# A change to a kernel

A Trainium2 kernel in raw Bass. Each change is traced through the code before it is run; then its result is given, and at the end why.

## The inputs

From the reference program:

~~~python
D_MODEL = 1024
BATCH = 1
SEQ = 512
DEPTH = 1
GRID_W = 64
CTX_LEN = 256
DN_HEADS = 4
DN_DK = 128
DN_DV = 128
DN_QK = DN_HEADS * DN_DK
DN_WIDTH = DN_HEADS * DN_DV
DN_CONV_DIM = 2 * DN_QK + DN_WIDTH
SHORT_CONV = 7
CHUNK = 64
CF_CH = 512
CF_K = 31
D_MIX = DN_WIDTH + CF_CH
OFF_Z = DN_CONV_DIM
OFF_BA = OFF_Z + DN_WIDTH
OFF_CF = OFF_BA + 4 * DN_HEADS
D_IN = OFF_CF + 2 * CF_CH
N_EXPERTS = 64
TOP_K = 6
N_GROUPS = 8
TOPK_GROUPS = 4
D_EXPERT = 256
D_SHARED = 256
ROUTED_SCALE = 2.5
MOE_BLOCK = 128
EPS = 1e-6
DEPTH_2 = 2
HEAD_DIM = 64
D_MIX_2 = D_MODEL
N_GH = 4
GROUP_W = N_GH * HEAD_DIM
IDX_HEADS = 8
IDX_DIM = 64
TOPK_MAX = 256
RET_THETA = 10000.0
GLA_DK = HEAD_DIM // 2
GLA_RANK = 16
GLA_TAU = 16.0
DIFF_DK = HEAD_DIM // 2
ROPE_THETA = 500000.0
ROPE_FRAC = 4
D_FF = 4 * D_MODEL
Q_BLOCK = 128
NEG_INF = -1e30
IN_COLS = sum(IN_SPLITS)
_drawn_inputs = setup_inputs
def setup_inputs(seed=0):
    out = dict(first_inputs(seed))
    for name, value in second_inputs(seed + 1).items():
        if name != "x":
            out[name + "_2"] = value
    return out
def setup_inputs(seed=0):
    import zlib
    import numpy as np
    out = dict(_drawn_inputs(seed))
    spreads = {}
    factors = {'c_ctx': 3.892,
     'dn_norm_g': 2.672,
     'cf_ln_g': 2.974,
     'cf_ln_b': 3.465,
     'attn_pre_g_2': 2.794,
     'attn_post_g_2': 5.723,
     'mlp_pre_g_2': 5.631,
     'mlp_post_g_2': 5.83,
     'gla_ba_2': 5.307,
     'lam_q1_2': 5.341,
     'lam_k1_2': 4.022,
     'lam_q2_2': 8.0,
     'lam_k2_2': 6.051,
     'head_norm_g_2': 5.362}
    for name, (base, spread) in spreads.items():
        noise = np.random.default_rng([zlib.crc32(name.encode()), seed]).standard_normal(out[name].shape)
        drawn = base * np.exp(spread * noise) if base else spread * noise
        out[name] = jnp.asarray(drawn.astype(out[name].dtype))
    for name, factor in factors.items():
        out[name] = (out[name] * factor).astype(out[name].dtype)
    return out
~~~

## The kernel

This version passes the check below. Parts that the changes do not touch are left out, as marked.

~~~python
from contextlib import ExitStack
import math
import numpy as np
import concourse.bass as bass
from concourse import mybir
F32 = mybir.dt.float32
I32 = mybir.dt.int32
U32 = mybir.dt.uint32
ACT = mybir.ActivationFunctionType
ALU = mybir.AluOpType
AX = mybir.AxisListType
P = 128
T = 512
NT = T // P
# ... lines 15 to 30 left out
        self.sem = nc.alloc_semaphore(name)
        ctx.sems.append(self.sem)
        self.n = self.base = 0
    def up(self, by=1):
        self.n += by
        return by
    def mark(self):
        self.base = self.n
    def at(self, k):
        return self.base + k
# ... lines 41 to 43 left out
        self.turned, self.copied = Signal(ctx, nc, name + "_turned"), Signal(ctx, nc, name + "_copied")
# ... lines 45 to 60 left out
        self.bank, self.ones, self.out = bank, ones, out
# ... lines 62 to 79 left out
    def dve(self):
        dve = self.nc.vector
        n, w, cond, out, landed, value = self.begin()
        dve.wait_ge(landed.sem, value)
        if n % 2 == 0 and n >= 4:
            dve.wait_ge(self.reduced.sem, n // 2 - 1)
        dve.tensor_scalar(out, w[:, 0, :], cond[:, 0:1], None, ALU.mult).then_inc(self.step.sem, self.step.up())
        for k in range(1, KD):
            dve.wait_ge(self.step.sem, self.step.n)
            signal = self.step if k < KD - 1 else self.scaled
            dve.scalar_tensor_tensor(out, w[:, k, :], cond[:, k:k + 1], out, ALU.mult, ALU.add).then_inc(signal.sem, signal.up())
# ... lines 91 to 134 left out
class RowModulation:
# ... lines 136 to 162 left out
    def act(self, bank):
# ... lines 164 to 168 left out
        act.activation(self.rows[n % 2][0:used, :], bank[0:used, 0:width], ACT.Copy).then_inc(self.copied.sem, self.copied.up())
# ... lines 170 to 177 left out
TA = NC_ + T
NTA = TA // P
# ... lines 180 to 216 left out
def mixers(nc, X, x_in, c, ctx_in, c_ctx, w_mod, b_mod, g_mix, w_in, w_out, conv_w, a_log, dt_bias, norm_g,
           cf_w, cf_b, cf_ln_g, cf_ln_b, c_2, mod_w_2, mod_later, consts):
    pe_, act_, dve_, pool_ = nc.tensor, nc.scalar, nc.vector, nc.gpsimd
    with Scope(nc) as ctx:
# ... lines 221 to 226 left out
        AR = sb("arena", KD * TA + H1 * TA + 2 * CBW + 2 * COW)
# ... lines 228 to 230 left out
        TOK = sb("tok", 2 * NTA * 512)
        Z = sb("z", NT * 512)
        CFO = sb("cf_o", 8 * T + NT * 512)
        SQ = sb("squares", 2 * TA)
# ... lines 235 to 237 left out
        VR, VC = SQ, sb("vcols", 2 * P)
        MC = sb("modcols", 32)
        S = sb("small", 512)
        NG, LG, LB = sb("norm_g", P), sb("ln_g", 512), sb("ln_b", 512)
        PS = ctx.enter_context(nc.psum_tensor("ps_a", [P, 8, 512], F32))
# ... lines 243 to 245 left out
        x3 = part(X, 0, NT * D, a=NT)
        c3 = part(Z, 0, NCT * D, a=NCT)
        xn = part(TOK, 0, NTA * D, a=NTA)
        hT = part(AR, 0, KD * TA, a=KD)
# ... lines 250 to 264 left out
        ms, rs = S[:, 0:8], S[:, 8:16]
# ... lines 266 to 288 left out
        before = [max([m for m in range(n) if slot_of[m] == slot_of[n]], default=None) for n in range(len(tiles))]
# ... lines 290 to 318 left out
        def loads_sp(sp):
            sp.dma_start(K[:, AK_ID:AK_TRI], consts[:, AK_ID:AK_TRI]).then_inc(ld_ident.sem, ld_ident.up(16))
            sp.dma_start(x3, x_in.rearrange("(t p) d -> p t d", p=P)).then_inc(ld_x.sem, ld_x.up(16))
# ... lines 322 to 346 left out
        def cond_act():
            act_.wait_ge(vec_cols.sem, 1)
            act_.activation(cse2, vb[:, CB2:CB2 + 8], ACT.Exp, scale=-1.0)
            act_.activation(cse, vc[:, V_C:V_C + 16], ACT.Exp, scale=-1.0).then_inc(silu_e.sem, silu_e.up())
# ... lines 351 to 375 left out
        def mod_act(ts):
            for t in ts:
                n = (MOD_SCALE + MOD_SHIFT).index(t)
                act_.wait_ge(mod_mm.sem, n + 1)
                act_.activation(MR[0:98, t * P:(t + 1) * P], PS[0:98, MOD_BANK[t], 0:P], ACT.Copy).then_inc(mod_rows.sem, mod_rows.up())
# ... lines 381 to 396 left out
        def shift_act():
            act_.wait_ge(mod_cols.sem, 2)
            act_.wait_ge(first_c.sem, 1)
            for k in range(KD):
                c_ = hT[:, k, 0:NC_]
                act_.activation(c_, c_, ACT.Identity, bias=mc[:, k, 1:2]).then_inc(c_shifted.sem, c_shifted.up())
# ... lines 403 to 417 left out
        def root_pool():
# ... lines 419 to 421 left out
            pool_.tensor_scalar(rs[:, 0:NTA], ms[:, 0:NTA], 1.0 / D, EPS, ALU.mult, ALU.add).then_inc(own_g.sem, own_g.up())
            pool_.wait_ge(own_g.sem, own_g.n)
            pool_.tensor_tensor(rs[:, 0:NTA], rs[:, 0:NTA], minus_half[:, 0:NTA], ALU.pow).then_inc(rs_s.sem, rs_s.up())
        def norm_c_act():
            act_.wait_ge(rs_s.sem, 1)
            for t in range(NCT):
                act_.activation(xn[:, t, :], c3[:, t, :], ACT.Copy, scale=rs[:, t:t + 1]).then_inc(c_norm.sem, c_norm.up())
        def norm_x_dve():
            dve_.wait_ge(rs_s.sem, 1)
            for t in range(NT):
                dve_.tensor_scalar(xn[:, NCT + t, :], x3[:, t, :], rs[:, NCT + t:NCT + t + 1], None, ALU.mult).then_inc(x_norm.sem, x_norm.up())
        def turned_act():
            for k in UNSCALED:
                bank = cturn.bank(act_)
                act_.activation(hT[:, k, 0:NC_], bank[:, 0:NC_], ACT.Copy).then_inc(cturn.copied.sem, cturn.copied.up())
        def turned_dve():
            for k in UNSCALED:
                bank = xturn.bank(dve_)
                dve_.tensor_copy(hT[:, k, NC_:TA], bank).then_inc(xturn.copied.sem, xturn.copied.up())
        def scaled_dve():
            dve_.wait_ge(mod_cols.sem, 1)
            for k in SCALED:
                bank = xturn.bank(dve_)
                dve_.tensor_scalar(hT[:, k, NC_:TA], bank, mc[:, 8 + k, 0:1], None, ALU.mult).then_inc(xturn.copied.sem, xturn.copied.up())
# ... lines 446 to 449 left out
        def scaled_act():
            act_.wait_ge(mod_cols.sem, 1)
            for k in SCALED:
                bank = cturn.bank(act_)
                act_.activation(hT[:, k, 0:NC_], bank[:, 0:NC_], ACT.Copy, scale=mc[:, 8 + k, 1:2]).then_inc(cturn.copied.sem, cturn.copied.up())
            act_.wait_ge(cturn.copied.sem, len(UNSCALED))
            for k in UNSCALED:
                c_ = hT[:, k, 0:NC_]
                act_.activation(c_, c_, ACT.Copy, scale=mc[:, 8 + k, 1:2]).then_inc(c_scaled.sem, c_scaled.up())
# ... lines 459 to 533 left out
        def proj_act():
# ... lines 535 to 544 left out
            act_.activation(first_bias, PS[:, BIAS_BANK, 0:2], ACT.Copy).then_inc(bias_ev.sem, bias_ev.up())
            act_.wait_ge(bias_ev.sem, 1)
            for n in range(12):
# ... lines 548 to 553 left out
                if n == 0:
                    act_.activation(x_to, x_from, ACT.Identity, bias=first_bias[:, 0:1]).then_inc(p_ev.sem, p_ev.up())
                    act_.activation(c_to, c_from, ACT.Identity, bias=first_bias[:, 1:2]).then_inc(p_ev.sem, p_ev.up())
                else:
                    act_.activation(x_to, x_from, ACT.Copy).then_inc(p_ev.sem, p_ev.up())
                    if n < 8:
                        act_.activation(c_to, c_from, ACT.Copy).then_inc(p_ev.sem, p_ev.up())
# ... lines 561 to 620 left out
        def ba_act():
            act_.wait_ge(ba_mm.sem, 1)
            act_.activation(BAR[0:80, :], PS[0:80, 0, 0:NC_], ACT.Copy).then_inc(ba_row.sem, ba_row.up())
        def ba_rows_act():
            act_.wait_ge(ba_rows.sem, 1)
            ba_s = S[:, 64:160].rearrange("p (s d c) -> p s d c", s=NTA, d=2)
            for half in range(2):
                src = PS[:, 1, half * P:half * P + 96].rearrange("p (j c) -> p j c", c=32)[:, :, 0:8]
                act_.activation(ba_s[:, half::2, 0, :], src, ACT.Copy).then_inc(ba_ev.sem, ba_ev.up())
            for step in range(NTA):
                t = TILE_AT[1][step]
                at = t % 2 * P + t // 2 * 32 + 8
                act_.activation(ba_s[:, step, 1, :], PS[:, 1, at:at + 8], ACT.Copy).then_inc(ba_ev.sem, ba_ev.up())
# ... lines 634 to 668 left out
        def l2_act():
            for n in range(2):
                for m in range(4 * n, 4 * n + 4):
                    act_.wait_ge(l_mm.sem, m + 1)
                    _, pieces, bank = vec_of(m)
                    for j, (a, b) in enumerate(pieces):
                        act_.activation(sqb[m][:, a:b], PS[:, bank + j, 0:b - a], ACT.Ln, bias=EPS).then_inc(l_ev.sem, l_ev.up())
                act_.wait_ge(l_ev.sem, l_ev.n)
                act_.activation(sq_all[n], sq_all[n], ACT.Exp, scale=-0.5,
                                bias=0.0 if n == 0 else -0.5 * float(np.log(P))).then_inc(l_rs.sem, l_rs.up())
# ... lines 679 to 683 left out
        def turned_kv_act():
            for t in range(NTA):
                for dst_ in (ktok, vtok):
                    bank = tturn.bank(act_)
                    act_.activation(dst_[:, t, :], bank, ACT.Copy).then_inc(tturn.copied.sem, tturn.copied.up())
# ... lines 689 to 755 left out
        def gates_act():
            act_.wait_ge(gs_in.sem, 2)
            act_.activation(beta, beta, ACT.Exp, scale=-1.0).then_inc(gs_e.sem, gs_e.up())
            act_.activation(tmp8, tmp8, ACT.Exp).then_inc(gs_e.sem, gs_e.up())
            act_.wait_ge(gs_e.sem, gs_e.n)
            act_.activation(tmp8, tmp8, ACT.Ln, bias=1.0).then_inc(gs_e.sem, gs_e.up())
# ... lines 762 to 981 left out
        def setup_act(s):
# ... lines 983 to 987 left out
            for d in range(2):
                for h in range(4):
                    act_.activation(dt[:, sq64(d, h)], PS[:, TB, sq64(d, h)], ACT.Relu, scale=-1.0, bias=scal(gc, s, d, h)).then_inc(r_relu.sem, r_relu.up())
            act_.wait_ge(r_relu.sem, r_relu.n)
            act_.activation(dt, dt, ACT.Exp, scale=-1.0).then_inc(dt_r.sem, dt_r.up())
# ... lines 993 to 996 left out
        def value_act(s, n):
            act_.wait_ge(vn_mm.sem, 2 * s + n + 1)
            act_.activation(vnew[n], PS[:, VB, :], ACT.Copy).then_inc(vn_ev.sem, vn_ev.up())
        def keys_act(s):
            act_.wait_ge(wk_mm.sem, s + 1)
            act_.activation(wt.rearrange("p (c w) -> p c w", c=2), PS[:, UB:UB + 2, :], ACT.Copy, scale=-1.0).then_inc(w_ev.sem, w_ev.up())
# ... lines 1003 to 1148 left out
        def cf_copy_act():
            for t in range(NT):
                b = cfturn.bank(act_)
                act_.activation(cft[:, t, :], b, ACT.Copy, accum_out=mu[:, t:t + 1]).then_inc(cfturn.copied.sem, cfturn.copied.up())
        def cf_square_act():
            act_.wait_ge(cf_sum.sem, 1)
            for t in range(NT):
                act_.activation(cc[:, t, :], cft[:, t, :], ACT.Square, bias=mu[:, t:t + 1], accum_out=vr[:, t:t + 1]).then_inc(cf_sq.sem, cf_sq.up())
        def cf_root_act():
            act_.wait_ge(cf_sq.sem, NT)
            act_.activation(vr, vr, ACT.Ln, scale=1.0 / 512, bias=EPS).then_inc(own_a.sem, own_a.up())
            act_.wait_ge(own_a.sem, own_a.n)
            act_.activation(vr, vr, ACT.Exp, scale=-0.5).then_inc(cf_rs.sem, cf_rs.up())
# ... lines 1162 to 1198 left out
        def heads_dve():
# ... lines 1200 to 1209 left out
            for t in range(NT):
                for half in range(2):
# ... lines 1212 to 1217 left out
                    dve_.tensor_tensor(x3[:, t, c_], x3[:, t, c_], tmp, ALU.add).then_inc(w_fin.sem, w_fin.up())
        def heads_out_act(k):
            turn = cturn_h if k >= 4 else dturn_h
            b = turn.bank(act_)
            act_.activation(heT[:, k, :], b, ACT.Copy).then_inc(turn.copied.sem, turn.copied.up())
# ... lines 1223 to 1400 left out
def moe(nc, X, mod, b_mod, g_ffn, router_w, router_bias, w_gate, w_up, w_down, s_gate, s_up, s_down,
        g_final, consts, XN, tile_src, tile_dst, tile_loaded, first_vectors, vectors_loaded, unit, kept, WK, y_low, y_high):
    pe_, act_, dve_, pool_ = nc.tensor, nc.scalar, nc.vector, nc.gpsimd
    h_rows = nc.dram_tensor("h_rows", [T, D], F32).ap()
    y_rows = nc.dram_tensor("y_rows", [T * 8, D], F32).ap()
    with Scope(nc) as ctx:
# ... lines 1407 to 1410 left out
        HT, SH, W, GY, SAS = kept.HT, kept.PN, kept.AR[:, 0:3 * 6144], kept.ring[:, 0:2 * RING_IO * D], kept.ring[:, 2 * RING_IO * D:8192]
        GB, GF = kept.GR[:, :], kept.GF
        R4, VC, MC, AT = [kept.AR[:, a:b] for a, b in zip(kept.LEFT, kept.LEFT[1:])]
# ... lines 1414 to 1418 left out
        S = sb("small", 64)
# ... lines 1420 to 1433 left out
        PS = ctx.enter_context(nc.psum_tensor("ps_m", [P, 8, 512], F32))
        x3 = X[:, :].rearrange("p (t d) -> p t d", t=NT)
        sh3 = SH[:, :].rearrange("p (t d) -> p t d", t=NT)
        xn = XN[:, :].rearrange("p (t d) -> p t d", t=NT)
        SQV = HT[:, 2 * D:4 * D]
        hT = HT[:, :].rearrange("p (k t) -> p k t", k=KD)
        rw = RW[:, :].rearrange("p (k e) -> p k e", k=KD)
        ident, strict, ones = K[:, BK_ID:BK_ID + P], K[:, BK_STRICT:BK_STRICT + P], K[:, BK_ONES:BK_ONES + P]
        ms, rs = S[:, 0:8], S[:, 8:12]
# ... lines 1443 to 1460 left out
        def mod_dve():
# ... lines 1462 to 1464 left out
            dve_.tensor_tensor(MC[:, :], VC[:, 24:40], VC[:, 0:16], ALU.add).then_inc(own_v.sem, own_v.up())
            dve_.wait_ge(own_v.sem, own_v.n)
            dve_.scalar_tensor_tensor(MC[:, 8:16], MC[:, 8:16], 1.0, VC[:, 16:24], ALU.add, ALU.mult).then_inc(mod_cols.sem, mod_cols.up())
# ... lines 1468 to 1476 left out
        def norm_act():
            for t in range(2):
                act_.activation(HT[:, t * D:(t + 1) * D], x3[:, t, :], ACT.Square, accum_out=ms[:, t:t + 1]).then_inc(sq.sem, sq.up())
            act_.wait_ge(rs_s.sem, 1)
            for t in range(2, NT):
                act_.activation(xn[:, t, :], x3[:, t, :], ACT.Copy, scale=rs[:, t:t + 1]).then_inc(xn_a.sem, xn_a.up())
            act_.wait_ge(mod_cols.sem, 1)
            for k in range(1, KD, 2):
                bank = oturn.bank(act_)
                act_.activation(hT[:, k, :], bank, ACT.Identity, scale=MC[:, 8 + k:9 + k], bias=MC[:, k:k + 1]).then_inc(oturn.copied.sem, oturn.copied.up())
        def rows_act():
            for n in range(2 * NT):
                bank = rturn.bank(act_)
                act_.activation(XN[:, n * 512:(n + 1) * 512], bank, ACT.Copy).then_inc(rturn.copied.sem, rturn.copied.up())
        def norm_pool():
            pool_.wait_ge(sq.sem, 2)
            pool_.wait_ge(sq_v.sem, 2)
            pool_.tensor_scalar(rs, ms[:, 0:NT], 1.0 / D, EPS, ALU.mult, ALU.add).then_inc(own_g.sem, own_g.up())
            pool_.wait_ge(own_g.sem, own_g.n)
            pool_.tensor_tensor(rs, rs, minus_half, ALU.pow).then_inc(rs_s.sem, rs_s.up())
# ... lines 1497 to 1500 left out
        def norm_dve():
            dve_.wait_ge(rs_s.sem, 1)
            for t in range(2):
                dve_.tensor_scalar(xn[:, t, :], x3[:, t, :], rs[:, t:t + 1], None, ALU.mult).then_inc(xn_s.sem, xn_s.up())
            dve_.wait_ge(mod_cols.sem, 1)
            for k in range(0, KD, 2):
                bank = eturn.bank(dve_)
                dve_.tensor_scalar(hT[:, k, :], bank, MC[:, 8 + k:9 + k], MC[:, k:k + 1], ALU.mult, ALU.add).then_inc(eturn.copied.sem, eturn.copied.up())
# ... lines 1509 to 1525 left out
        def router_pe():
            pe_.wait_ge(ld_rw.sem, 32)
            for t in range(NT):
                for k in range(KD):
                    mm = pe_.matmul(PS[:, 0, t * NE:(t + 1) * NE], hT[:, k, t * P:(t + 1) * P], rw[:, k, :], start=k == 0, stop=k == KD - 1)
            mm.then_inc(ro_mm.sem, ro_mm.up())
        def router_act():
            act_.wait_ge(ro_mm.sem, 1)
            act_.activation(scores, PS[:, 0, 0:NT * NE], ACT.Exp, scale=-1.0).then_inc(ro_e.sem, ro_e.up())
# ... lines 1535 to 1592 left out
        cnt, above_n, ties, rank, big, cap, base, tmp, extra, nob, upto, jump, before, huge, behind = [CB[0:NE, n:n + 1] for n in range(15)]
# ... lines 1594 to 1759 left out
        def shared_pe(c, m, k0=0, k1=KD):
            pe_.wait_ge(ld_sh.sem, 16 * 2)
            for k in range(k0, k1):
                mm = pe_.matmul(PS[:, 2 + 2 * c + m, :], shw[:, k, m, c * P:(c + 1) * P], hT[:, k, :], start=k == 0, stop=k == KD - 1)
# ... lines 1764 to 1779 left out
        def shared_down_act(n):
            act_.wait_ge(sd_mm.sem, n + 1)
            act_.activation(SH[:, n * 512:(n + 1) * 512], PS[:, 6 + n % 2, :], ACT.Copy).then_inc(sd_ev.sem, sd_ev.up())
# ... lines 1783 to 2020 left out
        def copy_x_act(s, done):
            act_.wait_ge(x_mm.sem, done + 1)
            act_.activation(GT[:, (s % 2) * D:(s % 2) * D + 512], PS[:, 0, :], ACT.Copy).then_inc(x_ev.sem, 1)
# ... lines 2024 to 2026 left out
        def out_act(ring, done, before):
# ... lines 2028 to 2030 left out
            act_.activation(YB[:, ring * D:ring * D + 512], PS[:, 4, :], ACT.Copy).then_inc(dn_ev_a.sem, 1)
        def act_blocks():
# ... lines 2033 to 2060 left out
            act_.activation(S[:, 61:62], S[:, 0:1], ACT.Copy).then_inc(y_all.sem, y_all.up())
# ... lines 2062 to 2114 left out
        def combine_sp(sp):
# ... lines 2116 to 2121 left out
            sp.dma_start(x3, x_rows.rearrange("(t p) d -> p t d", p=P)).then_inc(x_back.sem, x_back.up(16))
# ... lines 2123 to 2129 left out
        def combine_dve():
            dve_.tensor_copy(unit[:, :], ident).then_inc(own_v.sem, own_v.up())
            dve_.wait_ge(sd_ev.sem, 2 * NT)
            dve_.wait_ge(rows_back.sem, 16 * 2)
            def step():
                dve_.wait_ge(own_v.sem, own_v.n)
            for t in range(NT):
                dve_.tensor_tensor(sh3[:, t, :], sh3[:, t, :], GB[:, :], ALU.mult).then_inc(own_v.sem, own_v.up())
            step()
            dve_.wait_ge(x_back.sem, 16)
            for t in range(NT):
                dve_.tensor_tensor(x3[:, t, :], x3[:, t, :], sh3[:, t, :], ALU.add).then_inc(own_v.sem, own_v.up())
        block = ctx.enter_context(nc.Block())
        @block.sync
        def _(sp):
# ... lines 2145 to 2159 left out
            sp.dma_start(h_rows.rearrange("(t p) d -> p t d", p=P), xn).then_inc(rows_stored.sem, rows_stored.up(16))
            sp.dma_start(x_rows.rearrange("(t p) d -> p t d", p=P), x3).then_inc(x_out_s.sem, x_out_s.up(16))
# ... lines 2162 to 2201 left out
        def _(dve):
# ... lines 2203 to 2212 left out
            combine_dve()
# ... lines 2214 to 2227 left out
def at(col):
    o = 0
    for a, b in SEGS:
        if a <= col < b:
            return o + col - a
        o += b - a
    raise ValueError(col)
# ... lines 2235 to 2268 left out
class Kept:
    LEFT = (18432, 18688, 18752, 18768, 19280)
    def __init__(self, sb):
        self.HT, self.PN, self.GR = sb("hT", KD * T), sb("pT_notsel", 4096), sb("gates", D)
# ... lines 2273 to 2278 left out
def layers(nc, X, x_out, c_2, positions, mods, next_mod_w, params, consts, first_ring, first_loaded, unit, VR, ld_vec, first_rs,
           kept, WK, y_low, y_high):
    pe_, act_, dve_, pool_ = nc.tensor, nc.scalar, nc.vector, nc.gpsimd
    NL = len(params)
    with Scope(nc) as ctx:
# ... lines 2284 to 2293 left out
        VC = sb("vcols", R_ALL)
        MC = sb("modcols", 32)
        S = sb("small", 304)
# ... lines 2297 to 2300 left out
        PS = ctx.enter_context(nc.psum_tensor("ps_l", [P, 8, 512], F32))
        x3 = X[:, :].rearrange("p (t d) -> p t d", t=NT)
        hT = HT[:, :].rearrange("p (k t) -> p k t", k=KD)
        proj = AR[:, 0:PW * NT].rearrange("p (t c) -> p t c", t=NT)
        TB = AR[:, PW * NT:PW * NT + 12 * T].rearrange("p (b t) -> p b t", b=12)
        xn = PN[:, :].rearrange("p (t d) -> p t d", t=NT)
# ... lines 2307 to 2322 left out
        ms_b, ms_n, rs_b, rs_n = S[:, 0:8], S[:, 8:12], S[:, 12:16], first_rs
# ... lines 2324 to 2401 left out
        lam_s, lam_e, lam_row, lam_mm, lam_ready = sig("lam_s"), sig("lam_e"), sig("lam_row"), sig("lam_mm"), sig("lam_ready")
# ... lines 2403 to 2408 left out
        def lam_pe(l):
            if l == 0:
                pe_.wait_ge(ld_angle.sem, 16)
            pe_.wait_ge(lam_row.sem, l + 1)
            pe_.matmul(PS[:, LAM_BANK[l], 0:1], ones, lam[0:1, 2:3], start=True, stop=True).then_inc(lam_mm.sem, lam_mm.up())
# ... lines 2414 to 2428 left out
        def vectors_dve(l):
# ... lines 2430 to 2432 left out
            dve_.tensor_tensor(MC[:, :], VC[:, R_MOD:R_MOD + 32], VC[:, R_MODB:R_MODB + 32], ALU.add).then_inc(own_v.sem, own_v.up())
            dve_.wait_ge(own_v.sem, own_v.n)
            for sc, g in ((8, R_PRE1), (24, R_PRE2)):
                dve_.scalar_tensor_tensor(MC[:, sc:sc + 8], MC[:, sc:sc + 8], 1.0, VC[:, g:g + 8], ALU.add, ALU.mult).then_inc(mod_cols.sem, mod_cols.up())
            dve_.tensor_scalar(VC[:, R_HN + 6:R_HN + 8], VC[:, R_HN + 6:R_HN + 8], 1.0 - lam_inits[l], None, ALU.mult).then_inc(own_v.sem, own_v.up())
        def lam_dve(l):
            dve_.wait_ge(lam_mm.sem, l + 1)
            dve_.tensor_copy(lam[:, 3:4], PS[:, LAM_BANK[l], 0:1]).then_inc(lam_ready.sem, lam_ready.up())
        def cond_act():
            act_.wait_ge(vec_cols.sem, 1)
            act_.activation(cse, VC[:, R_C:R_C + 8], ACT.Exp, scale=-1.0).then_inc(silu_e.sem, silu_e.up())
# ... lines 2444 to 2486 left out
        def trig_act():
            act_.wait_ge(ang_ready.sem, 2)
            act_.activation(sin_all, sin_all, ACT.Sin).then_inc(trig.sem, trig.up())
            act_.activation(cos_all, cos_all, ACT.Sin).then_inc(trig.sem, trig.up())
        class Normed:
            def __init__(self, name, scale, shift):
                self.sq, self.var, self.rs, self.xn, self.turned, self.low, self.high = (
                    sig(f"{name}_{s}") for s in ("sq", "var", "rs", "xn", "turned", "low", "high"))
                self.scale, self.shift = scale, shift
            def squares(self, t, ready=None, value=None):
                if ready is not None:
                    act_.wait_ge(ready.sem, value)
                act_.activation(SM[:, 1024:2048], x3[:, t, :], ACT.Square, scale=1.0 / math.sqrt(D),
                                accum_out=ms_n[:, t:t + 1]).then_inc(self.sq.sem, self.sq.up())
                act_.wait_ge(self.sq.sem, self.sq.n)
            def pool(self, t):
                pool_.wait_ge(self.sq.sem, self.sq.at(t + 1))
                pool_.tensor_scalar(rs_n[:, t:t + 1], ms_n[:, t:t + 1], EPS, None, ALU.add).then_inc(self.var.sem, self.var.up())
                pool_.wait_ge(self.var.sem, self.var.n)
                pool_.tensor_tensor(rs_n[:, t:t + 1], rs_n[:, t:t + 1], minus_half[:, 0:1], ALU.pow).then_inc(self.rs.sem, self.rs.up())
            def dve(self, t):
# ... lines 2508 to 2513 stand in the diff
                    for k in range(4):
                        c = (4 * half + k) * P
                        mm = pe_.transpose(PS[:, 2 * t + half, k * P:(k + 1) * P], xn[:, t, c:c + P], ident)
                    mm.then_inc(self.turned.sem, self.turned.up())
            def low_act(self, t):
                act_.wait_ge(mod_cols.sem, mod_cols.at(2))
                act_.wait_ge(self.turned.sem, self.turned.at(2 * t + 1))
                for k in range(4):
                    act_.activation(hT[:, k, t * P:(t + 1) * P], PS[:, 2 * t, k * P:(k + 1) * P], ACT.Identity,
                                    scale=MC[:, self.scale + k:self.scale + k + 1], bias=MC[:, self.shift + k:self.shift + k + 1]).then_inc(self.low.sem, self.low.up())
            def high_dve(self, t):
                dve_.wait_ge(mod_cols.sem, mod_cols.at(2))
                dve_.wait_ge(self.turned.sem, self.turned.at(2 * t + 2))
# ... lines 2527 to 2532 stand in the diff
        class Back:
            def __init__(self, name, g):
                self.g = g
                self.mm, self.sq, self.sum, self.rs, self.added = (sig(name + s) for s in ("_mm", "_sq", "_sum", "_rs", "_added"))
            def one(self, src, w, m, last, k, t, half):
                return product(PS[:, 2 * t + half, :], src[:, 4 * m + k, t * P:(t + 1) * P], w[:, k, half * 512:(half + 1) * 512],
                               start=m == 0 and k == 0, stop=m == last and k == 3)
            def tile_pe(self, src, w, last, t):
# ... lines 2541 to 2544 left out
            def squares(self, t):
                act_.wait_ge(self.mm.sem, self.mm.at(t + 1))
                for half in range(2):
                    n = 2 * t + half
                    act_.activation(SM[:, half * 512:half * 512 + 512], PS[:, n, :], ACT.Square, scale=1.0 / math.sqrt(D),
                                    accum_out=ms_b[:, n:n + 1]).then_inc(self.sq.sem, self.sq.up())
                act_.wait_ge(self.sq.sem, self.sq.n)
            def pool(self, t):
                pool_.wait_ge(self.sum.sem, self.sum.at(t + 1))
                pool_.tensor_tensor(rs_b[:, t:t + 1], rs_b[:, t:t + 1], minus_half[:, 0:1], ALU.pow).then_inc(self.rs.sem, self.rs.up())
# ... lines 2555 to 2557 left out
            def dve(self, t):
                dve_.wait_ge(self.rs.sem, self.rs.at(t + 1))
                for half in range(2):
                    c = slice(half * 512, (half + 1) * 512)
                    dve_.scalar_tensor_tensor(xn[:, t, c], PS[:, 2 * t + half, :], rs_b[:, t:t + 1], GR[:, c], ALU.mult, ALU.mult).then_inc(own_v.sem, own_v.up())
                dve_.wait_ge(own_v.sem, own_v.n)
                dve_.tensor_tensor(x3[:, t, :], x3[:, t, :], xn[:, t, :], ALU.add).then_inc(self.added.sem, self.added.up())
        class BackHalves(Back):
            def half_squares(self, t, q):
                act_.wait_ge(down_added.sem, down_added.at(down_at("12" if t < 2 else "21", q)))
                act_.activation(SM[:, 1024 + q * 512:1536 + q * 512], y_half[q][:, t, :], ACT.Square, scale=1.0 / math.sqrt(D),
# ... lines 2569 to 2573 left out
            def dve(self, t):
                dve_.wait_ge(self.rs.sem, self.rs.at(t + 1))
                for half in range(2):
                    c = slice(half * 512, (half + 1) * 512)
                    dve_.scalar_tensor_tensor(xn[:, t, c], y_half[half][:, t, :], rs_b[:, t:t + 1], GR[:, c], ALU.mult, ALU.mult).then_inc(own_v.sem, own_v.up())
                dve_.wait_ge(own_v.sem, own_v.n)
                dve_.tensor_tensor(x3[:, t, :], x3[:, t, :], xn[:, t, :], ALU.add).then_inc(self.added.sem, self.added.up())
        sum_mm, x_added, final_s, fin_sq, fin_var, fin_rs = (sig(n) for n in ("sum_mm", "x_added", "final", "fin_sq", "fin_var", "fin_rs"))
        fin_ms, fin_r = S[:, 48:52], S[:, 52:56]
        def combine_pe(t):
            for ks, landed in ((range(Y_CUT), y_low[t]), (range(Y_CUT, N_PE), y_high[t])):
                pe_.wait_ge(landed.sem, 16)
                for half in range(2):
                    for k in ks:
                        mm = pe_.matmul(PS[:, 2 * t + half, :], diag[t][k], yk[t][:, k, half * 512:(half + 1) * 512], start=k == 0, stop=k == N_PE - 1)
                    if k == N_PE - 1:
                        mm.then_inc(sum_mm.sem, sum_mm.up())
        def picked_rows_dve(t):
            dve_.wait_ge(y_high[t].sem, 16)
            dve_.tensor_scalar(xn[:, t, :], yk[t][:, N_PE, :], WK[:, t * 8 + N_PE:t * 8 + N_PE + 1], None, ALU.mult).then_inc(own_v.sem, own_v.up())
            for k in range(N_PE + 1, TOP6):
                dve_.wait_ge(own_v.sem, own_v.n)
                dve_.scalar_tensor_tensor(xn[:, t, :], yk[t][:, k, :], WK[:, t * 8 + k:t * 8 + k + 1], xn[:, t, :], ALU.mult, ALU.add).then_inc(own_v.sem, own_v.up())
        def combine_dve(t):
            parts_ = [slice(0, D)] if t < NT - 1 else [slice(0, 512), slice(512, D)]
            dve_.wait_ge(own_v.sem, own_v.n)
            for n, c in enumerate(parts_):
                for half in range(2) if t < NT - 1 else [n]:
                    h = slice(half * 512, (half + 1) * 512)
                    dve_.wait_ge(sum_mm.sem, 2 * t + half + 1)
                    dve_.tensor_tensor(xn[:, t, h], xn[:, t, h], PS[:, 2 * t + half, :], ALU.add).then_inc(own_v.sem, own_v.up())
                dve_.wait_ge(own_v.sem, own_v.n)
                dve_.tensor_tensor(xn[:, t, c], xn[:, t, c], GR[:, c], ALU.mult).then_inc(own_v.sem, own_v.up())
                dve_.wait_ge(own_v.sem, own_v.n)
                signal = x_added if n == len(parts_) - 1 else own_v
                dve_.tensor_tensor(x3[:, t, c], x3[:, t, c], xn[:, t, c], ALU.add).then_inc(signal.sem, signal.up())
        def final_act(t):
            act_.wait_ge(x_added.sem, t + 1)
            act_.activation(SM[:, 0:D], x3[:, t, :], ACT.Square, accum_out=fin_ms[:, t:t + 1]).then_inc(fin_sq.sem, fin_sq.up())
            act_.wait_ge(fin_sq.sem, fin_sq.n)
# ... lines 2614 to 2619 left out
        def final_dve(t):
            dve_.wait_ge(fin_rs.sem, t + 1)
            dve_.scalar_tensor_tensor(x3[:, t, :], x3[:, t, :], fin_r[:, t:t + 1], GF, ALU.mult, ALU.mult).then_inc(final_s.sem, final_s.up())
        norm1, norm2 = Normed("n1", 8, 0), Normed("n2", 24, 16)
        back1, back2 = Back("attn", 0), BackHalves("mlp", 1)
        pr_mm, pr_ev, f_mm, f_ev = sig("pr_mm"), sig("pr_ev"), sig("fill_mm"), sig("fill_ev")
        rope_a, rope_bd, ta_mm, ta_ev, doubled = sig("rope_a"), sig("rope_bd"), sig("ta_mm"), sig("ta_ev"), sig("doubled")
# ... lines 2627 to 2639 left out
        def filler():
            w = None
            for n, (kind, s, t) in enumerate(FILL):
# ... lines 2643 to 2649 left out
                for k in range(KD):
                    if kind == "tok":
                        mm = product(out, hT[:, k, t * P:(t + 1) * P], w[:, k, :], start=k == 0, stop=k == KD - 1)
                    else:
                        mm = product(out, w[:, k, s * P:(s + 1) * P], hT[:, k, :], start=k == 0, stop=k == KD - 1)
# ... lines 2655 to 2667 left out
        def fill_act(name):
            upto = marks[name]
            while f_ev.n - f_ev.base < upto:
# ... lines 2671 to 2674 left out
                if kind == "tok":
                    o = at(SEGS[s][0])
                    act_.activation(proj[:, t, o:o + fill_cols(n)], src, ACT.Copy).then_inc(f_ev.sem, f_ev.up())
                else:
                    act_.activation((qT, kT)[s], src, ACT.Copy, scale=(float(np.float32(32.0 ** -0.5)), 1.0)[s]).then_inc(f_ev.sem, f_ev.up())
        wA = [None, None]
        def first_pe(t, s):
# ... lines 2682 to 2684 left out
            if s == 0:
                norm1.ready_pe(t)
            if t == NT - 1:
                pe_.wait_ge(ta_ev.sem, ta_ev.at(2))
            for k in range(KD):
                mm = product(PS[:, 2 * t + s, 0:b - a], hT[:, k, t * P:(t + 1) * P], wA[s][:, k, :], start=k == 0, stop=k == KD - 1)
            mm.then_inc(pr_mm.sem, pr_mm.up())
        def first_act(t, s):
# ... lines 2693 to 2695 left out
            act_.activation(proj[:, t, o:o + b - a], PS[:, 2 * t + s, 0:b - a], ACT.Copy).then_inc(pr_ev.sem, pr_ev.up())
# ... lines 2697 to 2727 left out
        def turn_first_pe(t):
            pe_.wait_ge(rope_a.sem, rope_a.at(4 * (t + 1)))
            if t == 0:
                norm1.ready_pe(3)
            if t == 3:
                pe_.wait_ge(ta_ev.sem, ta_ev.at(6))
# ... lines 2734 to 2753 left out
        def turn_first_act(t):
            if t == 0:
                act_.wait_ge(gates_ready.sem, gates_ready.at(1))
            for half in range(2):
                act_.wait_ge(ta_mm.sem, ta_mm.at(2 * t + half + 1))
                act_.activation(TB[:, 4 * half:4 * half + 4, t * P:(t + 1) * P],
                                PS[:, TA_BANKS[t][half], :].rearrange("p (b q) -> p b q", b=4), ACT.Copy).then_inc(ta_ev.sem, ta_ev.up())
        turn = Turn(nc, ctx, "turn_l", [PS[:, 4, :], PS[:, 5, :]], ident)
        signals += [turn.turned, turn.copied]
        BLK_B = [at(B_Q), at(B_Q) + P, at(B_K), at(B_K) + P]
        BLK_D = [at(D_Q), at(D_Q) + P, at(D_K), at(D_K) + P]
        def turn_b_pe(b):
            pe_.wait_ge(rope_bd.sem, rope_bd.at(4 * NT))
            pe_.wait_ge(ta_ev.sem, ta_ev.at(2 * NT))
# ... lines 2768 to 2771 left out
        def turn_act(dst):
            bank = turn.bank(act_)
            act_.activation(dst, bank, ACT.Copy).then_inc(turn.copied.sem, turn.copied.up())
        ix_mm, ix_relu, ix_acc, nb_ready = sig("ix_mm"), sig("ix_relu"), sig("ix_acc"), sig("nb_ready")
        relu4 = [SM[:, n * 512:(n + 1) * 512] for n in range(4)]
        def index_pe(i, a, b):
            s = (i + 1) * P
            pe_.wait_ge(ta_ev.sem, ta_ev.at(2 * (i + 1)))
# ... lines 2780 to 2842 left out
        def probs_pe(key, i):
            for j in range(i + 1):
                turn.pe([(sm[:, h, j * P:(j + 1) * P], slice(h * P, (h + 1) * P)) for h in range(4)])
            probs_turned[key, i] = turn.turned.n
# ... lines 2847 to 2867 left out
        def attend_max_dve(l, i, h):
            s = (i + 1) * P
            if i >= 1 and h == 0:
                dve_.wait_ge(turn.turned.sem, probs_turned["a", i - 1])
# ... lines 2872 to 2876 left out
        def attend_exp_act(i, h):
# ... lines 2878 to 2882 left out
            act_.activation(sm[:, h, 0:s], sm[:, h, 0:s], ACT.Exp, scale=0.125, bias=mx[:, h:h + 1],
# ... lines 2884 to 2927 left out
        def low_copy_act():
            act_.wait_ge(low_turned.sem, low_turned.at(1))
            act_.activation(bT[0:16, :], PS[0:16, 6, :], ACT.Copy).then_inc(low_copied.sem, low_copied.up())
        def low_act():
            act_.wait_ge(low_mm.sem, low_mm.at(1))
            act_.activation(bT, PS[:, 6, :], ACT.Abs, bias=VC[:, R_BA:R_BA + 1]).then_inc(low_abs.sem, low_abs.up())
            act_.wait_ge(low_abs.sem, low_abs.n)
            act_.activation(bT, bT, ACT.Exp, scale=-1.0).then_inc(own_a.sem, own_a.up())
            act_.wait_ge(own_a.sem, own_a.n)
            act_.activation(bT, bT, ACT.Ln, bias=1.0).then_inc(log_a.sem, log_a.up())
# ... lines 2938 to 2973 left out
        def gla_keys_act():
            act_.wait_ge(pv_mm.sem, pv_mm.at(4))
            act_.wait_ge(keys_turned.sem, keys_turned.at(1))
            act_.activation(PT[:, 0:512], PS[:, 0, :], ACT.Copy).then_inc(keys_copied.sem, keys_copied.up())
# ... lines 2978 to 3022 left out
        def gla_levels_act(i):
# ... lines 3024 to 3027 left out
            act_.activation(e, e, ACT.Exp, scale=-1.0).then_inc(gabs.sem, gabs.up())
# ... lines 3029 to 3120 left out
        def diff_exp_act(n):
            i, h = n // 4, n % 4
            s = (i + 1) * P
            if h == 0 and i >= 1:
                act_.wait_ge(pv_ev.sem, pv_ev.at(12 + i))
                act_.wait_ge(turn.turned.sem, probs_turned["d", i - 1])
# ... lines 3127 to 3129 left out
            for m in range(2):
                b = 2 * (n % 2) + m
                dst = sm[:, h, 0:s] if m == 0 else second[n % 2][:, 0:s]
                act_.activation(dst, PS[:, b, 0:s], ACT.Exp, scale=DSC, bias=mx[:, b:b + 1],
# ... lines 3134 to 3175 left out
        signals += [yturn.turned, yturn.copied]
# ... lines 3177 to 3179 left out
        def y_turn_act(k):
            bank = yturn.bank(act_)
            act_.activation(hT[:, k, :], bank, ACT.Copy, scale=VC[:, R_HN + k:R_HN + k + 1]).then_inc(yturn.copied.sem, yturn.copied.up())
# ... lines 3183 to 3188 left out
        low_lo, low_hi = hT[:, 0:4, 0:HT2], hT[:, 0:4, HT2:T]
        high_lo, high_hi = hT[:, 4:8, 0:HT2], hT[:, 4:8, HT2:T]
# ... lines 3191 to 3258 left out
        def mlp_pe(l):
            norm2.ready_pe(0)
            norm2.ready_pe(1)
# ... lines 3262 to 3266 left out
            norm2.ready_pe(2)
            norm2.ready_pe(3)
# ... lines 3269 to 3291 left out
        def mlp_act(l):
            act_.wait_ge(p1_mm.sem, p1_mm.at(1))
            act_.activation(cp1[0], bank_a[0], ACT.Copy).then_inc(part_copied.sem, part_copied.up())
            norm2.low_act(3)
            for j in range(PAIRS):
                s = j % 2
                act_.wait_ge(u2_mm.sem, u2_mm.at(j + 1))
                act_.activation(cp2[s], bank_a[s], ACT.Copy).then_inc(part_copied.sem, part_copied.up())
# ... lines 3300 to 3303 left out
                act_.activation(cp3[s], bank_a[s], ACT.Copy).then_inc(part_copied.sem, part_copied.up())
                if j + 1 < PAIRS:
                    act_.wait_ge(p1_mm.sem, p1_mm.at(j + 2))
                    act_.activation(cp1[1 - s], bank_a[1 - s], ACT.Copy).then_inc(part_copied.sem, part_copied.up())
# ... lines 3308 to 3331 left out
        def token_sums_dve(t):
            c = slice((t - 2) * P, (t - 1) * P)
            b11, b12, b21, b22 = low_lo[:, :, c], low_hi[:, :, c], high_lo[:, :, c], high_hi[:, :, c]
            for signal in (norm2.low, norm2.high):
# ... lines 3336 to 3367 left out
        def out_parts():
            w = take()
            for n, (t, half) in enumerate(PARTS):
# ... lines 3371 to 3374 left out
                for k in range(4):
                    mm = product(PS[:, part_bank(n), :], hT[:, k, t * P:(t + 1) * P], w[:, k, half * 512:(half + 1) * 512], start=k == 0, stop=k == 3)
# ... lines 3377 to 3386 left out
        def part_act(name):
            while part_ev.n - part_ev.base < part_marks[name]:
                n = part_ev.n - part_ev.base
                act_.wait_ge(part_mm.sem, part_mm.at(n + 1))
                act_.activation(part_of(*PARTS[n]), PS[:, part_bank(n), :], ACT.Copy).then_inc(part_ev.sem, part_ev.up())
# ... lines 3392 to 3394 left out
        def out_rest_pe(w, t, ks):
            for k in ks:
                for half in range(2):
                    mm = product(PS[:, 2 * t + half, :], hT[:, 4 + k, t * P:(t + 1) * P], w[:, k, half * 512:(half + 1) * 512],
# ... lines 3399 to 3461 left out
        def down_part_act(q):
# ... lines 3463 to 3465 left out
            act_.activation(part_1, down_bank("1"), ACT.Copy).then_inc(down_part.sem, down_part.up())
# ... lines 3467 to 3509 left out
                        down_out_dve(which, 0)
                if i == DG:
                    gate_dve(2 * l + 1)
                    if l + 1 < NL:
                        lam_first_dve(l + 1)
                        lam_row_dve(l + 1)
            for which in ("11", "u2", "u4"):
                down_out_dve(which, 1)
# ... lines 3518 to 3530 stand in the diff
                first_pe(0, 1)
                norm1.pe(2)
                first_pe(1, 0)
                norm1.pe(3)
                first_pe(1, 1)
            else:
                vectors_pe(l)
                lam_pe(l)
                down_tail_pe(l - 1)
                pe_.wait_ge(lam_ready.sem, l + 1)
                norm1.pe(0)
                norm1.pe(1)
                first_pe(0, 0)
                first_pe(0, 1)
                norm1.pe(2)
                norm1.pe(3)
                first_pe(1, 0)
                first_pe(1, 1)
            turn_first_pe(0)
# ... lines 3550 to 3557 stand in the diff
            fills[0], filled[0] = filler(), 0
            turn_first_pe(2)
            pe_.wait_ge(pr_ev.sem, pr_ev.at(2 * NT))
            fill_to(8)
            mark("turn3")
            turn_first_pe(3)
            fill_to(18)
            mark("index2")
# ... lines 3566 to 3647 left out
            pe_.wait_ge(turn.copied.sem, turn.turned.n)
            diff_scores_pe(0)
            pe_.wait_ge(yturn.copied.sem, yturn.turned.n)
# ... lines 3651 to 3666 left out
            pe_.wait_ge(turn.copied.sem, turn.turned.n)
            out_begin_pe(2)
            pe_.wait_ge(yturn.copied.sem, yturn.turned.n)
# ... lines 3670 to 3674 left out
            pe_.wait_ge(yturn.copied.sem, yturn.turned.n)
# ... lines 3676 to 3685 left out
            mlp_pe(l)
            down_pe(l)
            if l == NL - 1:
                down_tail_pe(l)
        def scalar_front(l):
            if l == 0:
                rows_sp(act_, 0)
                act_.dma_start(POS[:, :], positions.rearrange("(t p) -> p t", p=P), allow_slow_non_contiguous=True).then_inc(ld_pos.sem, ld_pos.up(16))
# ... lines 3694 to 3715 stand in the diff
                back2.half_squares(1, 1)
                norm1.squares(0, back2.added, back2.added.at(1))
                norm1.squares(1, back2.added, back2.added.at(2))
                back2.half_squares(2, 1)
                back2.half_squares(3, 1)
                norm1.low_act(0)
                norm1.low_act(1)
                norm1.squares(2, back2.added, back2.added.at(3))
                norm1.squares(3, back2.added, back2.added.at(4))
                first_act(0, 0)
                first_act(0, 1)
                norm1.low_act(2)
                norm1.low_act(3)
# ... lines 3729 to 3738 left out
        def scalar_attention(l):
# ... lines 3740 to 3771 left out
            low_act()
# ... lines 3773 to 3803 left out
            for t in range(2):
                back1.squares(t)
            for t in range(2):
                norm2.squares(t, back1.added, back1.added.at(t + 1))
            back1.squares(2)
            norm2.low_act(0)
            norm2.squares(2, back1.added, back1.added.at(3))
            norm2.low_act(1)
            back1.squares(3)
            norm2.low_act(2)
            norm2.squares(3, back1.added, back1.added.at(4))
# ... lines 3815 to 3820 left out
                back2.half_squares(t, 0)
            if l + 1 < NL:
                lam_act(l + 1)
            down_part_act(1)
            if l + 1 == NL:
                for t in range(NT):
                    back2.half_squares(t, 1)
        def vector_front(l):
# ... lines 3829 to 3857 stand in the diff
                down_out_dve("12", 1)
                back2.sums(0)
                back2.sums(1)
                back2.dve(0)
                back2.dve(1)
                vectors_dve(l)
                lam_dve(l)
                down_out_dve("u3", 1)
                down_out_dve("22", 1)
# ... lines 3867 to 3871 left out
                norm1.high_dve(0)
                back2.dve(2)
                norm1.high_dve(1)
                back2.dve(3)
                norm1.dve(2)
                norm1.dve(3)
                norm1.high_dve(2)
                norm1.high_dve(3)
                rope_first_dve(0)
# ... lines 3881 to 3886 stand in the diff
        def vector_attention(l):
            dve_.wait_ge(ld_const.sem, 16 * (l + 1))
            top_dve(1, {})
            index_dve(2)
            top_dve(2, {})
            index_dve(3)
            between = {4 * i + h: (lambda i=i, h=h: attend_max_dve(l, i, h)) for i in range(2) for h in range(4)}
            between[8] = lambda: attend_y_dve(0)
            between.update({9 + h: (lambda h=h: attend_max_dve(l, 2, h)) for h in range(4)})
# ... lines 3896 to 3934 left out
            norm2.high_dve(0)
            norm2.dve(2)
            norm2.high_dve(1)
            back1.sums(3)
            back1.dve(3)
            norm2.high_dve(2)
# ... lines 3941 to 3943 left out
            norm2.high_dve(3)
# ... lines 3945 to 3996 left out
        def gpsimd_mlp(l):
            if l + 1 < NL:
                pool_.wait_ge(norm2.turned.sem, norm2.turned.at(2 * NT))
# ... lines 4000 to 4005 left out
        def sync_program(sp):
# ... lines 4007 to 4032 left out
            for t in range(NT):
                sp.wait_ge(back2.added.sem, NT * (NL - 1) + t + 1)
                sp.dma_start(x_out[t * P:(t + 1) * P, :], x3[:, t, :]).then_inc(stored.sem, stored.up(16))
            sp.wait_ge(stored.sem, 16 * NT)
        closing = (back2.mm, back2.sq, back2.sum, back2.rs, back2.added, down_added, down_s, down_t, down_part, *down_mm.values())
# ... lines 4038 to 4058 left out
def program(nc, a, out, consts_a, consts_b, consts_c):
    with ExitStack() as ctx:
        X = ctx.enter_context(nc.sbuf_tensor("x", [P, NT * D], F32))
# ... lines 4062 to 4073 left out
        first_rs = ctx.enter_context(nc.sbuf_tensor("first_rs", [P, NT], F32))
# ... lines 4075 to 4078 left out
        kept = Kept(lambda name, cols: ctx.enter_context(nc.sbuf_tensor(name, [P, cols], F32)))
# ... lines 4080 to 4098 left out
~~~

## The check

Each version is built for the chip and then run in the instruction-level simulator with its race detector on. The run must end, and the outputs must be finite and agree with the reference within bounds. A version can fail by a data race, a semaphore race, a deadlock, NaN or inf, wrong values, a read of memory that it has not written, or a refusal by the build. The simulator fills memory that was never written with NaN and refuses most reads of bytes that still belong to an earlier tile.

## Change 1, to the kernel above

~~~diff
--- before.py
+++ after.py
@@ -2508,6 +2508,9 @@
                 if self.rs.at(t + 1) > 0:
                     dve_.wait_ge(self.rs.sem, self.rs.at(t + 1))
                 dve_.tensor_scalar(xn[:, t, :], x3[:, t, :], rs_n[:, t:t + 1], None, ALU.mult).then_inc(self.xn.sem, self.xn.up())
+            def scale_act(self, t):
+                act_.wait_ge(self.rs.sem, self.rs.at(t + 1))
+                act_.activation(xn[:, t, :], x3[:, t, :], ACT.Copy, scale=rs_n[:, t:t + 1]).then_inc(self.xn.sem, self.xn.up())
             def pe(self, t):
                 pe_.wait_ge(self.xn.sem, self.xn.at(t + 1))
                 for half in range(2):
@@ -2527,6 +2530,11 @@
                 for k in range(4, 8):
                     dve_.tensor_scalar(hT[:, k, t * P:(t + 1) * P], PS[:, 2 * t + 1, (k - 4) * P:(k - 3) * P], MC[:, self.scale + k:self.scale + k + 1],
                                        MC[:, self.shift + k:self.shift + k + 1], ALU.mult, ALU.add).then_inc(self.high.sem, self.high.up())
+            def high_act(self, t):
+                act_.wait_ge(self.turned.sem, self.turned.at(2 * t + 2))
+                for k in range(4, 8):
+                    act_.activation(hT[:, k, t * P:(t + 1) * P], PS[:, 2 * t + 1, (k - 4) * P:(k - 3) * P], ACT.Identity,
+                                    scale=MC[:, self.scale + k:self.scale + k + 1], bias=MC[:, self.shift + k:self.shift + k + 1]).then_inc(self.high.sem, self.high.up())
             def ready_pe(self, t):
                 pe_.wait_ge(self.low.sem, self.low.at(4 * (t + 1)))
                 pe_.wait_ge(self.high.sem, self.high.at(4 * (t + 1)))
@@ -3518,13 +3526,10 @@
         def tensor_front(l):
             if l == 0:
                 vectors_pe(0)
-                combine_pe(0)
-                lam_pe(0)
-                combine_pe(1)
-                combine_pe(2)
+                for t in range(3):
+                    combine_pe(t)
                 norm1.pe(0)
                 pe_.wait_ge(vec_cols.sem, 1)
-                pe_.wait_ge(lam_ready.sem, 1)
                 combine_pe(3)
                 first_pe(0, 0)
                 norm1.pe(1)
@@ -3550,8 +3555,13 @@
             first_pe(2, 0)
             first_pe(2, 1)
             turn_first_pe(1)
+            if l == 0:
+                norm1.ready_pe(3)
+                lam_pe(0)
             first_pe(3, 0)
             index_pe(1, 0, 4)
+            if l == 0:
+                pe_.wait_ge(lam_ready.sem, 1)
             first_pe(3, 1)
             index_pe(1, 4, 8)
         def tensor_attention(l):
@@ -3694,22 +3704,23 @@
                 act_.dma_start(K[:, K_INV:K_COLS], consts[:, K_INV:K_COLS]).then_inc(ld_angle.sem, ld_angle.up(16))
                 lam_act(0)
                 cond_act()
-                trig_act()
-                final_act(0)
-                norm1.squares(0, final_s, 1)
-                final_act(1)
-                norm1.squares(1, final_s, 2)
-                norm1.low_act(0)
-                final_act(2)
-                norm1.squares(2, final_s, 3)
+                for t in range(3):
+                    final_act(t)
+                    norm1.squares(t, final_s, t + 1)
+                    norm1.scale_act(t)
+                    if t == 1:
+                        norm1.low_act(0)
+                        norm1.high_act(0)
                 final_act(3)
                 norm1.low_act(1)
+                norm1.squares(3, final_s, 4)
+                norm1.scale_act(3)
                 first_act(0, 0)
-                norm1.squares(3, final_s, 4)
+                trig_act()
                 norm1.low_act(2)
                 first_act(0, 1)
+                norm1.low_act(3)
                 first_act(1, 0)
-                norm1.low_act(3)
                 first_act(1, 1)
             else:
                 back2.half_squares(0, 1)
@@ -3829,29 +3840,18 @@
             if l == 0:
                 vectors_dve(0)
                 lam_first_dve(0)
+                picked_rows_dve(0)
+                for t in range(NT):
+                    combine_dve(t)
+                    if t + 1 < NT:
+                        picked_rows_dve(t + 1)
+                        final_dve(t)
+                final_dve(3)
+                norm1.high_dve(1)
                 trig_dve()
+                norm1.high_dve(2)
                 cond_dve()
                 lam_row_dve(0)
-                picked_rows_dve(0)
-                lam_dve(0)
-                combine_dve(0)
-                picked_rows_dve(1)
-                final_dve(0)
-                combine_dve(1)
-                picked_rows_dve(2)
-                norm1.dve(0)
-                final_dve(1)
-                combine_dve(2)
-                norm1.high_dve(0)
-                norm1.dve(1)
-                picked_rows_dve(3)
-                final_dve(2)
-                combine_dve(3)
-                norm1.dve(2)
-                final_dve(3)
-                norm1.high_dve(1)
-                norm1.dve(3)
-                norm1.high_dve(2)
                 rope_first_dve(0)
                 norm1.high_dve(3)
             else:
@@ -3881,6 +3881,8 @@
             gate_dve(2 * l)
             rope_first_dve(1)
             rope_first_dve(2)
+            if l == 0:
+                lam_dve(0)
             first_rows_dve()
             index_dve(1)
             rope_first_dve(3)
~~~

### Trace

1. Hunks in order.
   - `scale_act(t)` added: ACT writes `xn[:, t, :]` from `x3` and `rs_n`, increments `xn`.
   - `high_act(t)` added: ACT reads bank 2t+1, writes `hT` k 4..7, increments `high`.
   - `tensor_front`: `lam_pe(0)` and the `lam_ready` wait leave the combine section.
   - `tensor_front`, later: `norm1.ready_pe(3)` and `lam_pe(0)` stand after `turn_first_pe(1)`; the `lam_ready` wait stands before `first_pe(3, 1)`.
   - `scalar_front`: `trig_act` moves later, scaling and `high_act(0)` come to ACT, `low_act(3)` precedes `first_act(1, 0)`.
   - `vector_front`: combine goes first; `trig_dve`, `cond_dve`, `lam_row_dve` later; `norm1.dve` and `high_dve(0)` go.
   - `lam_dve(0)` moves behind `rope_first_dve(2)`.

2. `scale_act` operands. ACT Copy with a per-partition scale from SBUF is legal. For t=0 the chain is `x_added` 1, `final_act(0)`, `final_s` 1, `squares(0)`, Pool `rs` 1, then the scaling. `combine_dve(0)` reads `xn[:, 0]` before it gives `x_added`, so the overwrite is ordered. For t=3 the two-part combine increments `x_added` only on its last part, giving 4. `xn` counts 1..4, all from ACT, and `norm1.pe(t)` waits for t+1. This closes.

3. `high` now has two incrementing engines in layer 0: 4 from ACT (t=0), 12 from DVE (t=1..3). Could DVE's t=1 increments meet `ready_pe(0)`'s wait for 4? `high_dve(1)` waits `turned` 4. PE gives that in `norm1.pe(1)`, which stands after `first_pe(0, 0)`, and that has passed `norm1.ready_pe(0)`. DVE therefore cannot start before the wait for 4 is met. This closes by `self.turned.at(2 * t + 2)`.

4. `high_act` has no `mod_cols` wait. Its only call follows `norm1.low_act(0)`, whose `act_.wait_ge(mod_cols.sem, mod_cols.at(2))` blocks the same queue. Bank 1 is read only by ACT at that time; `first_pe(0, 1)` comes after `ready_pe(0)`. Closed.

5. Is there a cycle in the front?
   - DVE `final_dve(2)` needs `final_act(2)`, which stands behind `low_act(0)`/`high_act(0)`. These need `norm1.pe(0)`, whose needs are the first three combines and `xn` 1. All are available.
   - `combine_pe(3)` then needs `vec_cols`, given early by DVE.
   - `low_act(1)` needs `turned` 3, hence `first_pe(0, 0)` and `xn` 2: available.
   - `trig_act` waits `ang_ready` 2; `trig_dve` stands behind `high_dve(1)`, `turned` 4: available.
   - `low_act(3)` needs `norm1.pe(3)`, after `first_pe(1, 0)`, which waits `low` 8 and `high` 8: both earlier on ACT and DVE.
   - The Pool order of final and norm steps is left out; if it alternates as ACT does, `scale_act` adds no cycle.
   - The scratch of `trig_dve` is also left out.

6. The late lambda chain. DVE waits `lam_mm` 1 after `rope_first_dve(2)`; its inputs come from `first_pe(2, *)`, which precedes `lam_pe(0)` on PE. `turn_first_pe(1)` waits `rope_a` 8, from `rope_first_dve(1)`. `index_pe(1, 0, 4)` waits `ta_ev` 4 from ACT. No cycle appears in printed lines.

7. Which bank does `lam_pe(0)` write? `LAM_BANK` is defined in left-out lines. In the version before, lambda ran after `combine_pe(0)` (banks 0, 1) and was read before `combine_dve(0)`, which still needed banks 0 and 1. No `lam_ready` wait stood before combines 1 and 2 (banks 2..5). The wait stood before `combine_pe(3)` (banks 6, 7). So the bank is 6 or 7. The new wait before `first_pe(3, 1)`, which writes 2*3+1 = 7, points to 7.

8. Who last used banks 6 and 7 at the new place? `norm1.pe(3)` wrote them, and `ready_pe(3)` covers its readers. But `turn_first_pe(0)` runs in between, and itself waits `norm1.ready_pe(3)` when t == 0. `first_pe` has `if t == NT - 1: pe_.wait_ge(ta_ev.sem, ta_ev.at(2))`: before writing banks 6 and 7 for t=3 it waits for both copies of tile 0's turns. The two guards together place `TA_BANKS[0]` in banks 6 and 7.

9. Does anything make `lam_pe(0)` wait for `ta_ev` 2? On PE the order is `turn_first_pe(0)`, `first_pe(2, 0)`, `first_pe(2, 1)`, `turn_first_pe(1)`, `ready_pe(3)`, `lam_pe(0)`, `first_pe(3, 0)`. The printed waits are `rope_a` 4, low/high 16, `rope_a` 8, low/high 16 again, then `ld_angle` 16 and `lam_row` 1. The `ta_ev` 2 wait comes only in `first_pe(3, 0)`, after the lambda matmul.

10. Could `rope_a` 8 imply `ta_ev` 2? `rope_first_dve(1)` needs tile 1's projection, copied by `first_act(1, 1)`. On ACT `turn_first_act(0)` lies behind that copy, and it additionally waits `gates_ready`. Nothing printed makes DVE wait for the turn copy before rotating tile 1. So ACT may still be reading `PS[:, TA_BANKS[0][half], :]` when PE writes `PS[:, LAM_BANK[0], 0:1]`. The Trainium skill's PSUM page says a TensorE write against a ScalarE read in one bank and quadrant is a collision even at disjoint columns. Here column 0 of the bank is also data that the copy needs. PE's own order does not help, because the other party is ACT.

11. Remaining places. `first_pe(3, 0)` writes bank 6 while DVE may read lambda in 7, with no overlap; `first_pe(3, 1)` waits `lam_ready` 1. The later reuse of `rs_n` by `norm2.pool` follows ACT's own `sq` increments, issued after `scale_act`. Both close.

12. Weighing. The two-engine `high` count closes through `turned` 4, and the front has no visible cycle. The unclosed place is the lambda matmul, written into a bank of the last pair without `ta_ev` 2 while ACT's copy of tile 0's turns may be pending. It rests on bank numbers inferred from the guards, since both tables are left out. The forecast is a data race in PSUM, with the left-out Pool order and trig scratch as lesser risks.

Verdict before the run: it fails with a data race (chance of passing: 24 in 100).

### Result

The version failed with a data race.

~~~text
PsumBankConflict: PSUM bank conflict (core 0): PE WRITE(ps_l) and the earlier Activation READ(ps_l) both use PSUM bank 7, partitions 0-31, and nothing orders them: the earlier instruction is Activation instruction #588 and engine PE is only synchronized with Activation instructions through #586.
Prior Instruction I-11343 : ACT Activation wait:S[ta_mm_l]>=2 out=[dt.float32@arena_set+15200:[[19296, 128], [512, 4], [1, 128]]] in=[dt.float32@ps_l_set+3584:[[4096, 128], [1, 512]], 0, 1, 0] func=ActivationFunctionType.Copy  update:S[ta_ev_l]++1
Current Instruction I-11220 :  PE Matmult wait:S[lam_row_l]>=1 out=[dt.float32@ps_l_set+3584:[[4096, 128], [1, 1]]] in=[dt.float32@small_l_set+90:[[304, 1], [1, 1]], dt.float32@consts_l_set+2984:[[3112, 1], [1, 128]]] start_tensor_calc=True stop_tensor_calc=True tile_size=(32, 128) tile_position=(0, 0)  update:S[lam_mm_l]++1
~~~

## Trying a fix

Steps 9 and 10 found this. The message's bank 7 is `LAM_BANK[0]`, Activation #588 is `turn_first_act(0)`'s second copy (`ta_mm_l` 2), and PE is synchronized only through #586. The repair must supply `ta_ev` 2 before `lam_pe(0)`.

~~~diff
--- before.py
+++ after.py
@@ -3558,4 +3558,5 @@
             if l == 0:
                 norm1.ready_pe(3)
+                pe_.wait_ge(ta_ev.sem, ta_ev.at(2))
                 lam_pe(0)
             first_pe(3, 0)
~~~

The count of 2 arrives only after both copies of tile 0, so the lambda matmul follows the read of bank 7. No cycle is added: `first_pe(3, 0)` already waits for 2, and the copies need `gates_ready`, likely from `gate_dve(0)`, which precedes `lam_dve(0)` on DVE. `first_pe(3, 1)` still waits `lam_ready` 1. The remaining risk is a second conflict after this place, such as an index bank in left-out lines. Chance of passing: 88 in 100.

The patched version passed the check.

The run confirms that `ta_ev` 2 before `lam_pe(0)` closes the conflict and that the wait ends; it was not run on a chip. The patch cures the fault. It gives up the overlap of the lambda matmul with tile 0's turn copies, which `first_pe(3, 0)` would wait for next anyway. That `gates_ready` comes from `gate_dve(0)` is a guess at left-out lines, marked as likely. By the printed lines, `lam_pe(0)` could also stand behind `first_pe(3, 0)`, which waits for `ta_ev` 2 and writes bank 6; that version was not run.

## Why change 1 failed

In the kernel before the change, `lam_pe(0)` ran after `combine_pe(0)`, before any turn used the bank. The rule is in the message and in the PSUM page of the Trainium skill: a TensorE write with a ScalarE read in one bank and quadrant is a collision, with error status and mostly wrong data for the reader. The missing order would be harmful on a chip if the two overlap.

The trace in hindsight. Steps 8 to 10 decided it and hold. The bank numbers in steps 7 and 8 were inferred from guards, since `LAM_BANK` and `TA_BANKS` are left out; the message confirms bank 7 for both accesses. Step 5 rested partly on the left-out Pool order and `trig_dve` scratch; the patched version shows no fault there in the simulator. Its pass likewise agrees with steps 3 and 6 on the shared `high` count and the late lambda chain. Step 9's list leaves out one printed wait, the `norm1.ready_pe(2)` in `first_pe(2, 0)` (low/high 12); it adds nothing after low/high 16.

To carry over. When a small matmul into a borrowed PSUM bank is moved later in PE's queue, find the last access to that bank, in the quadrants the matmul writes, by each other engine at the new place. Check that its completion is ordered before the matmul, by a wait on it or by a chain of waits, and not only before the next function's matmuls.
